# A change to a kernel

A Trainium2 kernel in raw Bass. Each change is traced through the code before it is run; then its result is given, and at the end why.

## The inputs

From the reference program:

~~~python
D_MODEL = 1024
BATCH = 1
SEQ = 1024
DEPTH = 1
DEC_BATCH = 1
DEC_SEQ = 64
PAST_LEN = 128
CHUNK = 64
EPS = 1e-6
A_HEADS = 8
A_HEAD_DIM = 64
A_WIDTH = A_HEADS * A_HEAD_DIM
BAND_CHUNKS = 8
BAND_PAST = BAND_CHUNKS * CHUNK
BAND_LEN = BAND_PAST + CHUNK
REL_CLIP = 128
MASK_VALUE = -1e30
R_HEADS = 4
R_KEY_DIM = 128
R_VAL_DIM = 128
R_QK_WIDTH = R_HEADS * R_KEY_DIM
R_V_WIDTH = R_HEADS * R_VAL_DIM
ROPE_BASE = 10000.0
P_HEADS = 8
P_KEYS = 128
P_EXPERTS = P_KEYS * P_KEYS
P_QUERY_DIM = 256
P_HALF = P_QUERY_DIM // 2
P_TOPK = 16
P_TOKEN_BLOCK = 128
IN_SIZES = (A_WIDTH, A_WIDTH, A_WIDTH, R_QK_WIDTH, R_QK_WIDTH, R_V_WIDTH, R_V_WIDTH, D_MODEL, D_MODEL)
IN_WIDTH = sum(IN_SIZES)
kernel_name = "streaming_band_attn_retention_peer"
_drawn_inputs = setup_inputs
def setup_inputs(seed: int = 0) -> dict:
    key = jax.random.key(seed)
    ks = jax.random.split(key, 20)
    f32 = jnp.float32
    def nrm(k, shape, scale):
        return jax.random.normal(k, shape, f32) * scale
    rows = min(BAND_PAST, PAST_LEN)
    return {
        "x_prompt": nrm(ks[0], (BATCH, SEQ, D_MODEL), 1.0),
        "x_sample": nrm(ks[1], (DEC_BATCH, DEC_SEQ, D_MODEL), 1.0),
        "cache_attn_k": nrm(ks[2], (DEPTH, DEC_BATCH, rows, A_HEADS, A_HEAD_DIM), 1.0),
        "cache_attn_v": nrm(ks[3], (DEPTH, DEC_BATCH, rows, A_HEADS, A_HEAD_DIM), 1.0),
        "state_retention": nrm(ks[4], (DEPTH, DEC_BATCH, R_HEADS, R_KEY_DIM, R_VAL_DIM), 0.5),
        "mix_norm_g": 1.0 + nrm(ks[5], (DEPTH, D_MODEL), 0.02),
        "w_in": nrm(ks[6], (DEPTH, D_MODEL, IN_WIDTH), D_MODEL ** -0.5),
        "attn_q_norm_g": 1.0 + nrm(ks[7], (DEPTH, A_HEAD_DIM), 0.02),
        "attn_k_norm_g": 1.0 + nrm(ks[8], (DEPTH, A_HEAD_DIM), 0.02),
        "attn_rel_bias": nrm(ks[9], (DEPTH, A_HEADS, 2 * REL_CLIP + 1), 0.1),
        "ret_out_norm_g": 1.0 + nrm(ks[10], (DEPTH, R_HEADS, R_VAL_DIM), 0.02),
        "w_branch_attn": nrm(ks[11], (DEPTH, A_WIDTH, D_MODEL), A_WIDTH ** -0.5),
        "w_branch_ret": nrm(ks[12], (DEPTH, R_V_WIDTH, D_MODEL), R_V_WIDTH ** -0.5),
        "w_out": nrm(ks[13], (DEPTH, D_MODEL, D_MODEL), D_MODEL ** -0.5),
        "ffn_norm_g": 1.0 + nrm(ks[14], (DEPTH, D_MODEL), 0.02),
        "peer_w_query": nrm(ks[15], (DEPTH, D_MODEL, P_HEADS * P_QUERY_DIM), D_MODEL ** -0.5),
        "peer_sub_keys": nrm(ks[16], (DEPTH, P_HEADS, 2, P_KEYS, P_HALF), P_HALF ** -0.5),
        "peer_expert_u": nrm(ks[17], (DEPTH, P_EXPERTS, D_MODEL), D_MODEL ** -0.5),
        "peer_expert_v": nrm(ks[18], (DEPTH, P_EXPERTS, D_MODEL), P_HEADS ** -0.5),
    }
def setup_inputs(seed=0):
    import zlib
    import numpy as np
    out = dict(_drawn_inputs(seed))
    spreads = {}
    factors = {'attn_q_norm_g': 8.0,
     'attn_k_norm_g': 2.981,
     'attn_rel_bias': 3.928,
     'ret_out_norm_g': 3.522,
     'cache_attn_k': 8.0,
     'cache_attn_v': 8.0,
     'ffn_norm_g': 3.274}
    for name, (base, spread) in spreads.items():
        noise = np.random.default_rng([zlib.crc32(name.encode()), seed]).standard_normal(out[name].shape)
        drawn = base * np.exp(spread * noise) if base else spread * noise
        out[name] = jnp.asarray(drawn.astype(out[name].dtype))
    for name, factor in factors.items():
        out[name] = (out[name] * factor).astype(out[name].dtype)
    return out
~~~

## The kernel

This version passes the check below. Parts that the changes do not touch are left out, as marked.

~~~python
import math
from contextlib import ExitStack
import numpy as np
import concourse.bass as bass
from concourse import mybir
F32 = mybir.dt.float32
BF16 = mybir.dt.bfloat16
F32R = mybir.dt.float32r
U32 = mybir.dt.uint32
ALU = mybir.AluOpType
ACT = mybir.ActivationFunctionType
AX = mybir.AxisListType
P = 128
D = 1024
KD = D // P
SEQ, DEC, PAST = 1024, 64, 128
NP = SEQ // P
NT = NP + 1
TOK = SEQ + DEC
TPAD = NT * P
EPS = 1e-6
AH, AD = 8, 64
AW = AH * AD
BAND = 512
BT = BAND // P
CLIP = 128
MASK = -1e30
RH, RD = 4, 128
RW = RH * RD
ZW = 3 * AW + 4 * RW + 2 * D
O_A, O_R, O_G = 0, 3 * AW, 3 * AW + 4 * RW
KSCALE = float(RD) ** -0.5
PH, PK, TOPK = 8, 128, 16
HC = 2 * PH
SLOTS = PH * TOPK
LOWEST = -3.0e38
CHUNK = 64
NS = 3
N0 = NS * P
HS = 64
S0 = N0 + HS
TD = TOK - S0
NTD = TD // P
def at(start, size):
    return slice(start, start + size) if isinstance(start, int) else bass.ds(start, size)
def after(eng, sem, value):
    if not isinstance(value, int) or value > 0:
        eng.wait_ge(sem, value)
def across(row, parts=P):
    return bass.AP(row.tensor, row.offset, [[0, parts]] + [list(x) for x in row.ap])
class Stage:
    def __init__(self, nc, name):
        self.nc, self.name, self.ctx, self.sems = nc, name, ExitStack(), []
    def __enter__(self):
        self.ctx.__enter__()
        return self
    def __exit__(self, *e):
        self.ctx.__exit__(*e)
        self.nc.clear_and_free_semaphores(self.sems)
        self.nc.all_engine_barrier()
    def sb(self, name, shape, dt=F32):
        return self.ctx.enter_context(self.nc.sbuf_tensor(f"{self.name}_{name}", shape, dt))
    def pb(self, name, shape):
        return self.ctx.enter_context(self.nc.psum_tensor(f"{self.name}_{name}", shape, F32))
    def sem(self, name):
        self.sems.append(self.nc.alloc_semaphore(name=f"{self.name}_{name}"))
        return self.sems[-1]
    def block(self):
        return self.ctx.enter_context(self.nc.Block())
def project(nc, d):
    NB = ZW // 512
    GR = 3
    GN = NT // GR
    with Stage(nc, "prj") as s:
        x = s.sb("x", [P, 2, GN, D])
        gain = s.sb("gain", [P, D])
        ident = s.sb("ident", [P, P])
        half = s.sb("half", [P, GN])
        ms = s.sb("ms", [P, NT])
        rs = s.sb("rs", [P, NT])
# ... lines 81 to 97 left out
        CH = KD // 2
# ... lines 99 to 103 left out
            def load(b):
                for c in range(CH):
                    after(sp, w_lo_ready, CH * b + c - 1)
                    sp.dma_start(w_raw[:, c % 2, :, :], w_v[:, 2 * c:2 * c + 2, at(b * 512, 512)]).then_inc(w_in[c % 2], 16)
            def load_x(g):
                after(sp, h_ready, GN * (g - 1))
                sp.dma_start(x[:, g % 2, :, :], d["x"].rearrange("(n p) c -> p n c", p=P)[:, GN * g:GN * g + GN, :]
                             ).then_inc(x_in[g], 16)
# ... lines 112 to 120 left out
        def _(pool):
            nc.gpsimd.memset(half[:, :], -0.5).then_inc(half_set, 1)
            pool.wait_ge(half_set, 1)
            for g in range(GR):
                pool.wait_ge(mean_ready, g + 1)
                nc.gpsimd.tensor_tensor(rs[:, GN * g:GN * g + GN], ms[:, GN * g:GN * g + GN], half[:, :], ALU.pow).then_inc(rs_ready, 1)
        @block.scalar
        def _(act):
            z_v = d["z"].rearrange("(n p) c -> p n c", p=P)
            def squares(g):
                act.wait_ge(x_in[g], 16)
                for i in range(GN * g, GN * g + GN):
                    after(act, squared, i)
                    nc.scalar.activation(sq, x[:, g % 2, i - GN * g, :], ACT.Square, accum_out=ms[:, i:i + 1]).then_inc(squared, 1)
            def high_h(g):
                for u in range(2 * GN):
                    i, c = GN * g + u // 2, u % 2
                    act.wait_ge(turned, 2 * i + c + 1)
                    nc.scalar.copy(hT[0][:, 4 * c:4 * c + 4, i * P:(i + 1) * P],
                                   tp[:, u % 3, :].rearrange("p (k t) -> p k t", k=4)).then_inc(hT_hi_ready, 1)
            def high_w(b, slot, chunks=range(CH)):
                for c in chunks:
                    act.wait_ge(w_in[c % 2], 32 * b + 16 * (c // 2) + 16)
                    after(act, z_ready, NT * (b - 1))
                    nc.scalar.copy(w_hi[:, slot, 2 * c:2 * c + 2, :], w_raw[:, c % 2, :, :]).then_inc(w_hi_ready, 1)
            def out(b, tiles):
                for i in tiles:
                    act.wait_ge(z_ready, NT * b + i + 1)
                    after(act, z_stored[i // GN], 16 * b)
                    nc.scalar.copy(zo[:, i, :], zp[:, bank(i), :]).then_inc(z_out, 1)
                    if i % GN == GN - 1:
                        act.wait_ge(z_out, NT * b + i + 1)
                        act.dma_start(z_v[:, i - GN + 1:i + 1, at(b * 512, 512)],
                                      zo[:, i - GN + 1:i + 1, :]).then_inc(z_stored[i // GN], 16)
            def step(b, slot, last=False):
                out(b, range(0, 3))
                if not last:
                    high_w(b + 1, 1 - slot, (0, 1))
                out(b, range(3, 5))
                if not last:
                    high_w(b + 1, 1 - slot, (2, 3))
                out(b, range(5, NT))
# ... lines 163 to 181 left out
        def _(dve):
            V = nc.vector
            def norm(g):
                dve.wait_ge(squared, GN * g + GN)
                V.tensor_scalar(ms[:, GN * g:GN * g + GN], ms[:, GN * g:GN * g + GN], 1.0 / D, EPS, ALU.mult, ALU.add
                                ).then_inc(mean_ready, 1)
                dve.wait_ge(rs_ready, g + 1)
                for u in range(GN):
                    i = GN * g + u
                    after(dve, turned, 2 * (i - GN) + 2)
                    V.scalar_tensor_tensor(out=h[:, u, :], in0=x[:, g % 2, u, :], scalar=rs[:, i:i + 1], in1=gain[:, :],
                                           op0=ALU.mult, op1=ALU.mult).then_inc(h_ready, 1)
            def low_h(g):
                for u in range(2 * GN):
                    i, c = GN * g + u // 2, u % 2
                    dve.wait_ge(hT_hi_ready, 2 * i + c + 1)
                    V.tensor_tensor(hT[1][:, 4 * c:4 * c + 4, i * P:(i + 1) * P], tp[:, u % 3, :].rearrange("p (k t) -> p k t", k=4),
                                    hT[0][:, 4 * c:4 * c + 4, i * P:(i + 1) * P].bitcast(F32), ALU.subtract).then_inc(hT_lo_ready, 1)
            def low_w(b, slot):
                for c in range(CH):
                    dve.wait_ge(w_hi_ready, CH * b + c + 1)
                    V.tensor_tensor(w_lo[:, slot, 2 * c:2 * c + 2, :], w_raw[:, c % 2, :, :],
                                    w_hi[:, slot, 2 * c:2 * c + 2, :].bitcast(F32), ALU.subtract).then_inc(w_lo_ready, 1)
# ... lines 205 to 221 left out
            def turn(g):
                for u in range(2 * GN):
                    i, c = GN * g + u // 2, u % 2
                    pe.wait_ge(h_ready, i + 1)
                    after(pe, hT_lo_ready, 2 * i + c - 2)
                    for k in range(4):
                        last = nc.tensor.transpose(tp[:, u % 3, k * P:(k + 1) * P],
                                                   h[:, u // 2, (4 * c + k) * P:(4 * c + k + 1) * P], ident[:, :])
                    last.then_inc(turned, 1)
# ... lines 231 to 253 left out
def gammas():
    return [1.0 - 2.0 ** (-5.0 - h) for h in range(RH)]
def mix(nc, d):
    with Stage(nc, "mix") as s:
# ... lines 258 to 291 left out
        tT = s.sb("tT", [P, KD, P])
        half = s.sb("half", [P, 16])
        qk_ms, qk_rs = s.sb("qk_ms", [P, 16]), s.sb("qk_rs", [P, 16])
        r_ms, r_rs = s.sb("r_ms", [P, RH]), s.sb("r_rs", [P, RH])
        f_ms, f_rs = s.sb("f_ms", [P, 1]), s.sb("f_rs", [P, 1])
        neg_max, den, rden = s.sb("neg_max", [P, AH]), s.sb("den", [P, AH]), s.sb("rden", [P, AH])
        S = s.pb("S", [P, 2, 1024])
        X = s.pb("X", [P, 3, 512])
        M = s.pb("M", [P, 512])
        heads4 = lambda ap: ap.rearrange("p (h e) -> p h e", h=RH)
        four = lambda ap: ap.rearrange("p (k t) -> p k t", k=4)
        BW = (BT + 1) * P
# ... lines 304 to 331 left out
        def steps(eng, step):
            for i in range(BT):
                step(i, i)
            with eng.Fori(BT, NP - 1) as i:
                step(i, BT)
            step(NP - 1, BT)
            step(NP, 1)
            step(NP + 1, 0)
            step(NP + 2, 0)
        def has(i):
            return not isinstance(i, int) or 0 <= i < NT
        def sample(i):
            return isinstance(i, int) and i == NP
        KEPT = NP - 1 - 2
        def keeps(i):
            return not isinstance(i, int) or i < KEPT
        def width(i, past):
            return P + DEC if sample(i) else (past + 1) * P
# ... lines 350 to 354 left out
            def load_z(m):
                after(sp, qk_squared, m)
                after(sp, qk_scaled, m)
                after(sp, v_ready, m)
                sp.dma_start(za[:, :], d["z"][at(m * P, P), O_A:O_R]).then_inc(za_in, 16)
                after(sp, rotated, m)
                sp.dma_start(zqk[:, :], d["z"][at(m * P, P), O_R:O_R + 2 * RW]).then_inc(zqk_in, 16)
                sp.dma_start(cs[:, :, :], d["cs"][at(m * P, P), :, :]).then_inc(zqk_in, 16)
            def load_vg(m):
                after(sp, update_ready, m)
                after(sp, r_silu, m)
                sp.dma_start(zvg[:, :], d["z"][at(m * P, P), O_R + 2 * RW:O_G]).then_inc(zvg_in, 16)
# ... lines 367 to 435 left out
        def _(pool):
            nc.gpsimd.memset(half[:, :], -0.5).then_inc(halves_set, 1)
            pool.wait_ge(halves_set, 1)
            def prepare(m):
                slot = 1 if sample(m) else m
                pool.wait_ge(za_in, 16 * m + 16)
                after(pool, h2_turned, 2 * (m - 2))
                if keeps(m - 3):
                    after(pool, h2_kept, 16 * (m - 2))
                nc.gpsimd.tensor_tensor(sq[:, :], za[:, 0:2 * AW], za[:, 0:2 * AW], ALU.mult).then_inc(qk_squared, 1)
                nc.gpsimd.tensor_copy(vals[:, slot, :], za[:, 2 * AW:3 * AW]).then_inc(v_ready, 1)
                pool.wait_ge(qk_mean, m + 1)
                nc.gpsimd.tensor_tensor(qk_rs[:, :], qk_ms[:, :], half[:, :], ALU.pow).then_inc(qk_rs_ready, 1)
            def rotary(m):
                pool.wait_ge(zqk_in, 32 * m + 32)
# ... lines 451 to 465 left out
            def step(i, past):
# ... lines 467 to 482 left out
                if has(i):
                    pool.wait_ge(r_mean, i + 1)
                    nc.gpsimd.tensor_tensor(r_rs[:, :], r_ms[:, :], half[:, 0:RH], ALU.pow).then_inc(r_rs_ready, 1)
                if has(i - 1):
                    pool.wait_ge(f_mean, i)
                    nc.gpsimd.tensor_tensor(f_rs[:, :], f_ms[:, :], half[:, 0:1], ALU.pow).then_inc(f_rs_ready, 1)
            nc.gpsimd.memset(qpad[:, :, :], 0.0).then_inc(zeros_set, 1)
            nc.gpsimd.memset(state[:, 0, :, :], 0.0).then_inc(zeros_set, 1)
# ... lines 491 to 495 left out
        def _(act):
# ... lines 497 to 508 left out
            def swish_gate(m):
                act.wait_ge(zvg_in, 16 * m + 16)
                after(act, r_ready, m)
                nc.scalar.activation(r_gate[:, :], zvg[:, RW:2 * RW], ACT.Sigmoid).then_inc(r_gate_in, 1)
            def step(i, past):
                def exp(h):
                    if has(i) and h < AH:
                        W = width(i, past)
                        act.wait_ge(softmax_in, AH * i + h + 1)
                        if h == 0:
                            after(act, den_ready, i)
                        nc.scalar.activation(sc[:, h % 2, 0:W], sc[:, h % 2, 0:W], ACT.Exp, scale=-1.0,
                                             bias=neg_max[:, h:h + 1], accum_out=den[:, h:h + 1]).then_inc(p_ready, 1)
                def probs_out(h):
                    if has(i):
                        act.wait_ge(p_turned, AH * i + h + 1)
                        after(act, o_ready, AH * i + h - 1)
                        if sample(i):
                            nc.scalar.copy(pT[:, h % 2, 0, :], S[:, h % 2, 0:P])
                            nc.scalar.copy(pT[0:DEC, h % 2, 1, :], S[0:DEC, h % 2, P:2 * P]).then_inc(p_out, 1)
                        else:
                            nc.scalar.copy(pT[:, h % 2, 0:past + 1, :].rearrange("p k t -> p (k t)"),
                                           S[:, h % 2, 0:(past + 1) * P]).then_inc(p_out, 1)
# ... lines 532 to 584 left out
        def _(dve):
            V = nc.vector
            def norms_mean(m):
                dve.wait_ge(qk_squared, m + 1)
                V.tensor_reduce(qk_ms[:, :], sq[:, :].rearrange("p (h e) -> p h e", e=AD), AX.X, ALU.add).then_inc(qk_summed, 1)
                dve.wait_ge(qk_summed, m + 1)
                V.tensor_scalar(qk_ms[:, :], qk_ms[:, :], 1.0 / AD, EPS, ALU.mult, ALU.add).then_inc(qk_mean, 1)
# ... lines 592 to 605 left out
            def step(i, past):
                st = 1 if sample(i) else 0
                b0 = (BT - past) * P
                def softmax(h):
                    if has(i):
                        W = width(i, past)
                        dve.wait_ge(scores_ready, AH * i + h + 1)
                        after(dve, p_turned, AH * i + h - 1)
                        V.memset(mark[:, h:h + 1], 0.0)
                        V.tensor_tensor_reduce(out=sc[:, h % 2, 0:W], in0=S[:, h % 2, 0:W], in1=bias8[:, h, b0:b0 + W],
                                               scale=-float(AD) ** -0.5, scalar=-LOWEST, op0=ALU.add, op1=ALU.min,
                                               accum_out=neg_max[:, h:h + 1]).then_inc(softmax_in, 1)
                def gate(n):
                    if has(i - 1):
                        dve.wait_ge(gates_ready, i)
                        dve.wait_ge(branch_ready, 4 * (i - 1) + n + 1)
                        V.tensor_tensor(zg[:, n * 512:(n + 1) * 512], zg[:, n * 512:(n + 1) * 512], X[:, (2, 0, 1, 2)[n], :],
                                        ALU.mult).then_inc(gated, 1)
# ... lines 624 to 709 left out
        def _(pe):
            def mm(out, a, b, start=True, stop=True):
                return nc.tensor.matmul(out, a, b, start=start, stop=stop)
            def turn(bank, src):
                for k in range(4):
                    last = nc.tensor.transpose(X[:, bank, k * P:(k + 1) * P], src(k), ident[:, :])
                return last
            def turn_q(m):
                if sample(m):
                    pe.wait_ge(m_out, 2 * (m - 1))
                    pe.wait_ge(cache_in, 32)
                    turn(1, lambda k: qk[:, AW + k * P:AW + (k + 1) * P]).then_inc(cache_turned, 1)
                    pe.wait_ge(keys_ready, m + 1)
                pe.wait_ge(qk_ready, m + 1)
                after(pe, m_out, 2 * (m - 1))
                turn(1, lambda k: qk[:, k * P:(k + 1) * P]).then_inc(q_turned, 1)
            def turn_k(m):
                pe.wait_ge(q_padded, 2 * m + 2)
                turn(1, lambda k: qk[:, AW + k * P:AW + (k + 1) * P]).then_inc(k_turned, 1)
            def turn_ret(m):
                pe.wait_ge(rotated, m + 1)
                after(pe, x2_ready, 2 * (m - 1) - 1)
                turn(2, lambda k: rot[:, k, :]).then_inc(rq_turned, 1)
                after(pe, x2_ready, 2 * (m - 1))
                turn(0, lambda k: rot[:, RH + k, :]).then_inc(rk_turned, 1)
            def step(i, past):
# ... lines 736 to 738 left out
                def scores(h):
                    if has(i) and h < AH:
                        W = width(i, past)
                        after(pe, p_out, AH * i + h - 1)
                        last = mm(S[:, h % 2, 0:min(W, 512)], qpad[:, h, :], keysT[:, h // 2, at(first, min(W, 512))])
                        if W > 512:
                            last = mm(S[:, h % 2, 512:W], qpad[:, h, :], keysT[:, h // 2, at(first + 512, W - 512)])
                        last.then_inc(scores_ready, 1)
                def turn_probs(h):
                    if has(i):
                        pe.wait_ge(p_ready, AH * i + h + 1)
                        for k in range(n_keys):
                            w_ = DEC if sample(i) and k == 1 else P
                            last = nc.tensor.transpose(S[0:w_, h % 2, k * P:(k + 1) * P], sc[:, h % 2, k * P:k * P + w_], ident[:, :])
                        last.then_inc(p_turned, 1)
# ... lines 754 to 765 left out
                def inner_products():
                    pe.wait_ge(rq_ready, i + 1)
                    pe.wait_ge(rk_ready, i + 1)
                    for h in range(RH):
                        last = mm(X[:, 0, h * P:(h + 1) * P], rkT[:, h, :], rqT[:, h, :])
                    last.then_inc(inner_ready, 1)
                def retention():
                    pe.wait_ge(inner_scaled, i + 1)
                    pe.wait_ge(rqd_ready, i + 1)
                    pe.wait_ge(zvg_in, 16 * i + 16)
                    after(pe, state_ready, RH * i)
                    for h in range(RH):
                        mm(X[:, 0, h * RD:(h + 1) * RD], inner[:, h, :], zvg[:, h * RD:(h + 1) * RD], stop=False)
                        last = mm(X[:, 0, h * RD:(h + 1) * RD], rqdT[:, h, :], state[:, st, h, :], start=False)
                    last.then_inc(ret_ready, 1)
                def update():
                    pe.wait_ge(k_decayed, i + 1)
                    if has(i - 1):
                        pe.wait_ge(r_out, i)
                    for h in range(RH):
                        last = mm(X[:, 1, h * RD:(h + 1) * RD], rot[:, RH + h, :], zvg[:, h * RD:(h + 1) * RD])
                    last.then_inc(update_ready, 1)
# ... lines 788 to 822 left out
                def project_half(n):
                    if has(i - 1):
                        if isinstance(i, int) and i == 1 and n == 0:
                            pe.wait_ge(w_o_in, 16)
                        pe.wait_ge(m_out, 2 * (i - 1) + 2)
                        for k in range(KD):
                            last = mm(X[:, (2, 0)[n], :], tT[:, k, :], w_o[:, k, n * 512:(n + 1) * 512],
                                      start=(k == 0), stop=(k == KD - 1))
                        last.then_inc(proj_ready, 1)
# ... lines 832 to 898 left out
def route(nc, d):
    COVER = ((0, 0, 1, 16), (16, 1, 3, 8), (40, 4, 4, 4), (56, 8, 8, 1))
    assert all(any(a0 <= a < a0 + n and (a + 1) * (w + 1) > TOPK for _, a0, n, w in COVER) for a in range(TOPK))
    CANDS = 64
    GROUPS = ((0,), (1, 2), (3, 4), (5, 6), (7, 8))
    GT = 2
    GW = GT * P
    def beside(t):
        g = next(n for n, tiles in enumerate(GROUPS) if t in tiles)
        u, n = t - GROUPS[g][0], len(GROUPS[g])
        return g, u, range(HC * u // n, HC * (u + 1) // n) if g + 1 < len(GROUPS) else ()
    with Stage(nc, "rt") as s:
# ... lines 911 to 986 left out
            def queries_out(g, part):
                for hc in part:
                    act.wait_ge(q_ready, HC * g + hc + 1)
                    n = len(GROUPS[g]) * P
                    nc.scalar.copy(qT[:, g % 2, hc, 0:n], qp[:, hc % 3, 0:n]).then_inc(q_out, 1)
            def exp(t):
                act.wait_ge(shifted, t + 1)
                nc.scalar.activation(shift[:, :, :], shift[:, :, :], ACT.Exp).then_inc(expd, 1)
# ... lines 995 to 1026 left out
        def _(dve):
            V = nc.vector
# ... lines 1029 to 1033 left out
            def take_wait():
                V.memset(mark[:, :], 0.0)
# ... lines 1036 to 1128 left out
            def numbers(t):
                dve.wait_ge(decoded, t + 1)
                after(dve, kept, 32 * t)
                V.scalar_tensor_tensor(out=eid[:, :], in0=out[:, 0, :], scalar=float(PK), in1=out[:, 1, :],
                                       op0=ALU.mult, op1=ALU.add).then_inc(eid_ready, 1)
# ... lines 1134 to 1175 left out
            def turn(t):
                if t < NS:
                    return
                pe.wait_ge(out_ready, t + 1)
                pe.wait_ge(decoded, t + 1)
                after(pe, outT_ready, t - NS)
                for c in range(3):
                    last = nc.tensor.transpose(tp[:, c * P:(c + 1) * P], out[:, c, :], ident[:, :])
                last.then_inc(out_turned, 1)
# ... lines 1185 to 1193 left out
def spread(nc, d):
    B = 8
    BANKS = 4
    with Stage(nc, "spr") as s:
# ... lines 1198 to 1210 left out
        spread_ready, g_out = s.sem("spread_ready"), s.sem("g_out")
        g_stored = [s.sem("g_stored0"), s.sem("g_stored1")]
        FREE = 2
        block = s.block()
        def tiles(eng, body):
            with eng.Fori(0, NTD // 2) as pair:
                body(2 * pair, 0, pair, P)
                body(2 * pair + 1, 1, pair, P)
            body(NTD - 1, 0, NTD // 2, P)
        def steps(t, n):
            return enumerate([t * (P // B) + q for q in range(n // B)])
        @block.sync
        def _(sp):
            sp.dma_start(rt[:, :, :], d["route"]).then_inc(rt_in, 16)
            sp.sem_inc(g_stored[0], 16)
            sp.sem_inc(g_stored[1], 16)
            def body(t, slot, pair, n):
                sp.wait_ge(g_out, t * (P // B) + n // B + BANKS)
                sp.dma_start(d["gates"].rearrange("j i t -> i j t")[:, :, at(t * P, n)],
                             g[:, slot, :, 0:n]).then_inc(g_stored[slot], 16)
            tiles(sp, body)
            sp.wait_ge(g_stored[0], 16 * (NTD // 2) + 32)
            sp.wait_ge(g_stored[1], 16 * (NTD // 2) + 16)
        @block.gpsimd
        def _(pool):
            nc.gpsimd.iota(iota[:, :], [[1, P]], base=0, channel_multiplier=0,
                           allow_small_or_imprecise_dtypes=True).then_inc(iota_set, 1)
        @block.vector
        def _(dve):
            dve.wait_ge(iota_set, 1)
            nc.vector.tensor_copy(iotas[:, :, :], iota[:, :].rearrange("p (k o) -> p k o", o=1).broadcast_to([P, P, B])
                                  ).then_inc(tables, 1)
            dve.wait_ge(rt_in, 16)
            nc.vector.tensor_copy(place[:, :, :], rt[:, 0:2, :]).then_inc(tables, 1)
            dve.wait_ge(tables, 2)
            def body(t, slot, pair, n):
                for q, step in steps(t, n):
                    tok = t * P + q * B
                    number = lambda c: place[:, c, at(tok, B)].rearrange("p (o b) -> p o b", o=1).broadcast_to([P, P, B])
                    nc.vector.tensor_tensor(hot_j[:, q % 2, :, :], iotas[:, :, :], number(1), ALU.is_equal).then_inc(hot_j_ready, 1)
                    dve.wait_ge(rows_ready, step + 1)
                    nc.vector.tensor_tensor(hot_i[:, q % 2, :, :], iotas[:, :, :], number(0), ALU.is_equal).then_inc(hot_i_ready, 1)
                    dve.wait_ge(hot_j_ready, step + 1)
                    dve.wait_ge(spread_ready, step + 1)
                    nc.vector.tensor_tensor(cols[:, q % 2, :, :], hot_j[:, q % 2, :, :].rearrange("p k b -> p b k"),
                                            rt[:, 2, at(tok, B)].rearrange("p (b o) -> p b o", o=1).broadcast_to([P, B, P]),
                                            ALU.mult).then_inc(cols_ready, 1)
            tiles(dve, body)
        @block.tensor
        def _(pe):
            pe.sem_inc(spread_ready, FREE)
            def body(t, slot, pair, n):
                for q, step in steps(t, n):
                    pe.wait_ge(rows_ready, step + 1 + FREE)
                    pe.wait_ge(cols_ready, step + 1)
                    pe.wait_ge(g_out, step + 1)
                    for b in range(B):
                        last = nc.tensor.matmul(gp[:, q % BANKS, b * P:(b + 1) * P], rows[:, q % 2, b, :], cols[:, q % 2, b, :],
                                                start=True, stop=True)
                    last.then_inc(spread_ready, 1)
            tiles(pe, body)
        @block.scalar
        def _(act):
            act.sem_inc(rows_ready, FREE)
            act.sem_inc(g_out, BANKS)
            def body(t, slot, pair, n):
                act.wait_ge(g_stored[slot], 16 * pair + 16)
                def copy_rows(q, step):
                    act.wait_ge(hot_i_ready, step + 1)
                    act.wait_ge(spread_ready, step + 1)
                    nc.scalar.copy(rows[:, q % 2, :, :], hot_i[:, q % 2, :, :].rearrange("p k b -> p b k")).then_inc(rows_ready, 1)
                def gates_out(q, step):
                    act.wait_ge(spread_ready, step + 1 + FREE)
                    nc.scalar.copy(g[:, slot, :, at(q * B, B)],
                                   gp[:, q % BANKS, :].rearrange("p (t j) -> p j t", t=B)).then_inc(g_out, 1)
                for q, step in steps(t, n):
                    copy_rows(q, step)
                    if q:
                        gates_out(q - 1, step - 1)
                gates_out(q, step)
            tiles(act, body)
def experts(nc, d):
    NQ = PK // 2
    NG = 2
    GW = TD // NG
    ND = 2 * NTD
    RING = 8
    PARTS = ((NS, SLOTS // 2),) + tuple((t, SLOTS) for t in range(NS))
    NP_ = len(PARTS)
    PHASES = 2 * NP_
    START = [sum(PARTS[r % NP_][1] for r in range(p)) for p in range(PHASES + 1)]
    PICKS = START[NP_]
    FIRST = [-(-NQ * n // START[PHASES]) for n in START]
    BETWEEN = (1, 2, 1, 2, 1, 2, 2, 1, 2, 1)
    LATE = (0, 0, 2, 2, 2, 2, 2, 2, 2, 1)
    UPS = 2 * NG * KD
    def phase_of(q):
        return max(p for p in range(PHASES) if FIRST[p] <= q)
    def picks_of(q):
        p = phase_of(q)
        n, i, many = FIRST[p + 1] - FIRST[p], q - FIRST[p], PARTS[p % NP_][1]
        return range(START[p] + many * i // n, START[p] + many * (i + 1) // n)
    def column(n):
        p = max(p for p in range(PHASES) if START[p] <= n)
        return PARTS[p % NP_][0] * SLOTS + n - START[p]
    assert all(len(picks_of(q)) <= sum(LATE if q in FIRST[1:] else BETWEEN) for q in range(NQ))
    with Stage(nc, "exp") as s:
        h2 = [s.sb("h2_hi", [P, KD, TD], F32R), s.sb("h2_lo", [P, KD, TD], F32R)]
        acc = s.sb("acc", [P, NTD, D])
        u_raw = s.sb("u_raw", [P, 2, KD * P])
        v_raw = s.sb("v_raw", [P, 2, D])
        u = [s.sb("u_hi", [P, 2, KD * P], F32R), s.sb("u_lo", [P, 2, KD * P], F32R)]
        v = [s.sb("v_hi", [P, 4, D], F32R), s.sb("v_lo", [P, 4, D], F32R)]
        gt = s.sb("gt", [P, 2, TD])
        am = [s.sb("am_hi", [P, 2, 2, TD], F32R), s.sb("am_lo", [P, 2, 2, TD], F32R)]
        ring = s.sb("ring", [P, RING, D])
        own = s.sb("own", [P, 2, D])
        eid = s.sb("eid", [P, PICKS], U32)
        gate = s.sb("gate", [P, PICKS])
        dot = s.sb("dot", [P, PICKS])
        up = s.pb("up", [P, NG, 512])
        now = s.pb("now", [P, D])
        vp = s.pb("vp", [P, 4, 512])
        staged = acc[:, :, :].rearrange("p a b -> p (a b)").rearrange("p (k t) -> p k t", k=KD)
        names = """h2_in0 h2_in1 h2_in2 h2_in3 h2_hi_ready h2_lo_ready acc_in u_in0 u_in1 v_in0 v_in1 g_in0 g_in1
            u_hi_ready u_lo_ready v_hi_ready v_lo_ready up_ready gelu_ready prod_ready am_hi_ready am_lo_ready
            down_ready added y_stored eid_in gate_in own_in0 own_in1 taken dot_gelu weighed now_set now_out
            half_zeroed half_ready own_stored""".split()
        (h2_in0, h2_in1, h2_in2, h2_in3, h2_hi_ready, h2_lo_ready, acc_in, u_in0, u_in1, v_in0, v_in1, g_in0, g_in1,
         u_hi_ready, u_lo_ready, v_hi_ready, v_lo_ready, up_ready, gelu_ready, prod_ready, am_hi_ready, am_lo_ready,
         down_ready, added, y_stored, eid_in, gate_in, own_in0, own_in1, taken, dot_gelu, weighed, now_set, now_out,
         half_zeroed, half_ready, own_stored) = [s.sem(n) for n in names]
        u_in, v_in, g_in, own_in = (u_in0, u_in1), (v_in0, v_in1), (g_in0, g_in1), (own_in0, own_in1)
        h2_in = (h2_in0, h2_in1, h2_in2, h2_in3)
        row_in = [s.sem(f"row_in{r}") for r in range(RING)]
        block = s.block()
        def cols(g):
            return slice(g * GW, g * GW + GW)
        def own_loaded(p):
            return 16 * (p // 2 + 1) + (16 if p % 2 == 0 else 0)
        def load_picks(eng, out, src, sem):
            eng.dma_start(out[:, 0:N0].rearrange("p (t s) -> p t s", s=SLOTS),
                          src[0:NS, :, :].rearrange("t p s -> p t s")).then_inc(sem, 16)
            for c in range(2):
                eng.dma_start(out[HS * c:HS * c + HS, N0:PICKS], src[NS, 0:HS, HS * c:HS * c + HS]).then_inc(sem, 16)
        @block.sync
        def _(sp):
            load_picks(sp, eid, d["eid"], eid_in)
            for c in range(2):
                sp.dma_start(own[HS * c:HS * c + HS, 0, :], d["h2"][N0:N0 + HS, :]).then_inc(own_in[0], 16)
            def load(j, slot):
                after(sp, u_lo_ready, j - 1)
                sp.dma_start(u_raw[:, slot, :], d["u"][at(j, 1), :, :].rearrange("o p n -> p (o n)")).then_inc(u_in[slot], 16)
                after(sp, v_lo_ready, j - 1)
                sp.dma_start(v_raw[:, slot, :], d["v"].rearrange("(i j) e -> j i e", j=PK)[at(j, 1), :, :]
                             .rearrange("o i e -> i (o e)")).then_inc(v_in[slot], 16)
                after(sp, prod_ready, NG * j - 2)
                sp.dma_start(gt[:, slot, :], d["gates"][at(j, 1), :, :].rearrange("o i t -> i (o t)")).then_inc(g_in[slot], 16)
            load(0, 0)
            sp.dma_start(own[:, 1, :], d["h2"][0:P, :]).then_inc(own_in[1], 16)
            load(1, 1)
            load_picks(sp, gate, d["gate"], gate_in)
            sp.wait_ge(h2_lo_ready, KD)
            sp.dma_start(acc[:, :, :], d["x2"][S0:TOK, :].rearrange("(t p) e -> p t e", p=P)).then_inc(acc_in, 16)
            with sp.Fori(1, NQ) as q:
                load(2 * q, 0)
                load(2 * q + 1, 1)
            for t in range(NTD):
                sp.wait_ge(added, ND * (NQ - 1) + 2 * t + 2)
                if t < NTD - 1:
                    sp.dma_start(d["yp"][S0 + t * P:S0 + t * P + P, :], acc[:, t, :]).then_inc(y_stored, 16)
                else:
                    sp.dma_start(d["yp"][S0 + t * P:SEQ, :], acc[0:P - DEC, t, :]).then_inc(y_stored, 16)
                    sp.dma_start(d["ys"][:, :], acc[P - DEC:P, t, :]).then_inc(y_stored, 16)
            sp.wait_ge(y_stored, 16 * NTD + 16)
        @block.gpsimd
        def _(pool):
            def split_u(j):
                pool.wait_ge(u_hi_ready, j + 1)
                nc.gpsimd.tensor_tensor(u[1][:, j % 2, :], u_raw[:, j % 2, :], u[0][:, j % 2, :].bitcast(F32),
                                        ALU.subtract).then_inc(u_lo_ready, 1)
            def split_v(j):
                pool.wait_ge(v_hi_ready, j + 1)
                nc.gpsimd.tensor_tensor(v[1][:, j % 4, :], v_raw[:, j % 2, :], v[0][:, j % 4, :].bitcast(F32),
                                        ALU.subtract).then_inc(v_lo_ready, 1)
            def fetch(n):
                if n >= 2 * PICKS:
                    return
                after(pool, taken, n - RING + 1)
                c = column(n)
                nc.gpsimd.indirect_dma_start(
                    out=ring[:, n % RING, :], out_offset=None, in_=d["u_rows"] if n < PICKS else d["v"],
                    in_offset=bass.IndirectOffsetOnAxis(ap=eid[:, c:c + 1], axis=0)).then_inc(row_in[n % RING], 16)
            pool.wait_ge(eid_in, 48)
            for n in range(RING):
                fetch(n)
            split_u(0)
            for q in range(NQ):
                ahead = [n + RING for n in picks_of(q)]
                split_u(2 * q + 1)
                for n in ahead[0:4]:
                    fetch(n)
                split_v(2 * q)
                for n in ahead[4:7]:
                    fetch(n)
                if q + 1 < NQ:
                    split_u(2 * q + 2)
                for n in ahead[7:11]:
                    fetch(n)
                split_v(2 * q + 1)
                for n in ahead[11:]:
                    fetch(n)
                if q == FIRST[NP_ - 1] + 1:
                    pool.wait_ge(now_set, NP_ - 1)
                    pool.wait_ge(v_lo_ready, 2 * q + 2)
                    nc.gpsimd.memset(own[HS:P, 0, :], 0.0).then_inc(half_zeroed, 1)
                    pool.wait_ge(half_zeroed, 1)
        @block.scalar
        def _(act):
            h2_v = d["h2T"].rearrange("(k p) t -> p k t", p=P)
            for k in range(0, KD, 2):
                act.dma_start(staged[:, k:k + 2, :], h2_v[:, k:k + 2, S0:TOK]).then_inc(h2_in[k // 2], 16)
            for k in range(KD):
                act.wait_ge(h2_in[k // 2], 16)
                nc.scalar.copy(h2[0][:, k, :], staged[:, k, :]).then_inc(h2_hi_ready, 1)
            def high_u(j, o, q):
                act.wait_ge(u_in[o], 16 * q + 16)
                after(act, up_ready, NG * j - 2)
                nc.scalar.copy(u[0][:, o, :], u_raw[:, o, :]).then_inc(u_hi_ready, 1)
            def high_v(j, slot, q):
                act.wait_ge(v_in[slot % 2], 16 * q + 16)
                after(act, down_ready, ND * (q - 1))
                nc.scalar.copy(v[0][:, slot, :], v_raw[:, slot % 2, :]).then_inc(v_hi_ready, 1)
            def gelu(j, g):
                act.wait_ge(up_ready, NG * j + g + 1)
                nc.scalar.activation(up[:, g, 0:GW], up[:, g, 0:GW], ACT.Gelu).then_inc(gelu_ready, 1)
            def high_am(j, g, half, o, q):
                act.wait_ge(prod_ready, NG * j + g + 1)
                after(act, down_ready, ND * (q - 1))
                nc.scalar.copy(am[0][:, half, o, cols(g)], up[:, g, 0:GW]).then_inc(am_hi_ready, 1)
            def turn_over(q):
                p = phase_of(q)
                if q == FIRST[p] and p:
                    act.wait_ge(taken, START[p])
                    if p < NP_:
                        act.wait_ge(own_in[p % 2], own_loaded(p))
                        nc.scalar.copy(now[:, :], own[:, p % 2, :]).then_inc(now_set, 1)
                    elif p == NP_:
                        nc.scalar.activation(dot[:, :], dot[:, :], ACT.Gelu).then_inc(dot_gelu, 1)
                    elif p == NP_ + 1:
                        nc.scalar.copy(own[0:HS, 0, :], now[HS:P, :]).then_inc(now_out, 1)
                    else:
                        nc.scalar.copy(own[:, (p - 1) % 2, :], now[:, :]).then_inc(now_out, 1)
                if q == FIRST[p] + 1 and p == NP_ + 1:
                    act.wait_ge(half_ready, 1)
                    act.dma_start(d["yp"][N0:S0, :], own[0:HS, 0, :]).then_inc(own_stored, 16)
                elif q == FIRST[p] + 1 and p > NP_ + 1:
                    store(p - 1)
                elif q == FIRST[p] + 3 and 1 <= p < PHASES - 1:
                    r, t = p + 1, PARTS[(p + 1) % NP_][0]
                    if r <= NP_ + 1:
                        act.wait_ge(now_set, r - 1)
                    else:
                        act.wait_ge(own_stored, 16 * (r - NP_ - 1))
                    rows = P if t < NS else HS
                    act.dma_start(own[0:rows, r % 2, :], d["h2" if r < NP_ else "x2"][t * P:t * P + rows, :]
                                  ).then_inc(own_in[r % 2], 16)
            def store(p):
                t = PARTS[p % NP_][0]
                act.wait_ge(now_out, p - NP_ + 1)
                act.dma_start(d["yp"][t * P:t * P + P, :], own[:, p % 2, :]).then_inc(own_stored, 16)
            def step(q, half, first=False, next_u=True):
                if not first:
                    gelu(2 * q - 1, 1)
                    turn_over(q)
                high_u(2 * q + 1, 1, q)
                if not first:
                    high_am(2 * q - 1, 1, 1 - half, 1, q - 1)
                high_v(2 * q, 2 * half, q)
                gelu(2 * q, 0)
                high_am(2 * q, 0, half, 0, q)
                gelu(2 * q, 1)
                if next_u:
                    high_u(2 * q + 2, 0, q + 1)
                high_am(2 * q, 1, half, 0, q)
                gelu(2 * q + 1, 0)
                high_v(2 * q + 1, 2 * half + 1, q)
                high_am(2 * q + 1, 0, half, 1, q)
            high_u(0, 0, 0)
            act.wait_ge(own_in[0], 32)
            nc.scalar.copy(now[:, :], own[:, 0, :]).then_inc(now_set, 1)
            for q in range(NQ):
                step(q, q % 2, first=q == 0, next_u=q < NQ - 1)
            gelu(PK - 1, 1)
            high_am(PK - 1, 1, 1, 1, NQ - 1)
            act.wait_ge(taken, 2 * PICKS)
            nc.scalar.copy(own[:, (PHASES - 1) % 2, :], now[:, :]).then_inc(now_out, 1)
            store(PHASES - 1)
            act.wait_ge(own_stored, 16 * NP_)
        @block.vector
        def _(dve):
            V = nc.vector
            for k in range(KD):
                dve.wait_ge(h2_hi_ready, k + 1)
                V.tensor_tensor(h2[1][:, k, :], staged[:, k, :], h2[0][:, k, :].bitcast(F32), ALU.subtract).then_inc(h2_lo_ready, 1)
            def product(j, g):
                if g == 0:
                    dve.wait_ge(g_in[j % 2], 16 * (j // 2) + 16)
                dve.wait_ge(gelu_ready, NG * j + g + 1)
                V.tensor_tensor(up[:, g, 0:GW], up[:, g, 0:GW], gt[:, j % 2, cols(g)], ALU.mult).then_inc(prod_ready, 1)
            def low_am(j, g):
                dve.wait_ge(am_hi_ready, NG * j + g + 1)
                half, o = j // 2 % 2, j % 2
                V.tensor_tensor(am[1][:, half, o, cols(g)], up[:, g, 0:GW], am[0][:, half, o, cols(g)].bitcast(F32), ALU.subtract
                                ).then_inc(am_lo_ready, 1)
            def add(q, m):
                n = ND * (q - 1) + m
                t, c = m // 2, slice(m % 2 * 512, m % 2 * 512 + 512)
                if n == 0:
                    dve.wait_ge(acc_in, 16)
                dve.wait_ge(down_ready, n + 1)
                V.tensor_tensor(acc[:, t, c], acc[:, t, c], vp[:, n % 4, :], ALU.add).then_inc(added, 1)
            def begin(p):
                if p < NP_:
                    dve.wait_ge(now_set, p + 1)
                    return
                if p == NP_:
                    dve.wait_ge(half_zeroed, 1)
                else:
                    dve.wait_ge(now_out, p - NP_)
                if p == NP_ + 1:
                    V.tensor_tensor(own[0:HS, 0, :], own[0:HS, 0, :], now[0:HS, :], ALU.add).then_inc(half_ready, 1)
                    dve.wait_ge(half_ready, 1)
                dve.wait_ge(own_in[p % 2], own_loaded(p))
            def pick(n):
                r, c = n % RING, column(n)
                dve.wait_ge(row_in[r], 16 * (n // RING) + 16)
                if n in START:
                    begin(START.index(n))
                if n < PICKS:
                    V.tensor_tensor_reduce(out=ring[:, r, :], in0=now[:, :], in1=ring[:, r, :], scale=1.0, scalar=0.0,
                                           op0=ALU.mult, op1=ALU.add, accum_out=dot[:, c:c + 1]).then_inc(taken, 1)
                elif n in START:
                    V.scalar_tensor_tensor(out=now[:, :], in0=ring[:, r, :], scalar=dot[:, c:c + 1],
                                           in1=own[:, START.index(n) % 2, :], op0=ALU.mult, op1=ALU.add).then_inc(taken, 1)
                else:
                    dve.wait_ge(taken, n)
                    V.scalar_tensor_tensor(out=now[:, :], in0=ring[:, r, :], scalar=dot[:, c:c + 1], in1=now[:, :],
                                           op0=ALU.mult, op1=ALU.add).then_inc(taken, 1)
            def weigh():
                dve.wait_ge(gate_in, 48)
                dve.wait_ge(dot_gelu, 1)
                V.tensor_tensor(dot[:, :], dot[:, :], gate[:, :], ALU.mult).then_inc(weighed, 1)
                dve.wait_ge(weighed, 1)
            for q in range(NQ):
                left = list(picks_of(q))
                for m in range(ND):
                    if q:
                        add(q, m)
                    if m == 2:
                        product(2 * q, 0)
                    elif m == 4:
                        product(2 * q, 1)
                    elif m == 7:
                        product(2 * q + 1, 0)
                    elif m == 9:
                        product(2 * q + 1, 1)
                    if q == FIRST[NP_] and m == 1:
                        weigh()
                    for _ in range((LATE if q in FIRST[1:] else BETWEEN)[m]):
                        if left:
                            pick(left.pop(0))
                    if m == 0 and q:
                        low_am(2 * q - 1, 1)
                    elif m == 2:
                        low_am(2 * q, 0)
                    elif m == 5:
                        low_am(2 * q, 1)
                    elif m == 7:
                        low_am(2 * q + 1, 0)
            for m in range(ND):
                add(NQ, m)
                if m == 0:
                    low_am(PK - 1, 1)
        @block.tensor
        def _(pe):
            passes = ((0, 0), (0, 1), (1, 0))
            def up_part(q, w):
                o, g, k = w // (NG * KD), w // KD % NG, w % KD
                j = 2 * q + o
                if k == 0:
                    if g == 0:
                        pe.wait_ge(u_lo_ready, j + 1)
                    after(pe, am_lo_ready, NG * j + g - 1)
                if isinstance(q, int) and q == 0 and w < KD:
                    pe.wait_ge(h2_lo_ready, k + 1)
                for n, (a, b) in enumerate(passes):
                    last = nc.tensor.matmul(up[:, g, 0:GW], u[a][:, o, k * P:(k + 1) * P], h2[b][:, k, cols(g)],
                                            start=(k == 0 and n == 0), stop=(k == KD - 1 and n == 2))
                if k == KD - 1:
                    last.then_inc(up_ready, 1)
            def down_part(q, half, m):
                t, c = m // 2, slice(m % 2 * 512, m % 2 * 512 + 512)
                bank = (2 * (1 - half) + m) % 4
                if m == 0:
                    pe.wait_ge(v_lo_ready, 2 * q)
                    pe.wait_ge(am_lo_ready, 4 * q - 1)
                if m == 4:
                    pe.wait_ge(am_lo_ready, 4 * q)
                after(pe, added, ND * (q - 1) + m - 3)
                for o in range(2):
                    for n, (a, b) in enumerate(passes):
                        last = nc.tensor.matmul(vp[:, bank, :], am[b][:, 1 - half, o, t * P:t * P + P],
                                                v[a][:, 2 * (1 - half) + o, c], start=(o == 0 and n == 0), stop=(o == 1 and n == 2))
                last.then_inc(down_ready, 1)
            def step(q, half, up_=True, down=True):
                for m in range(ND):
                    if up_:
                        for w in range(UPS * m // ND, UPS * (m + 1) // ND):
                            up_part(q, w)
                    if down:
                        down_part(q, half, m)
            step(0, 0, down=False)
            step(1, 1)
            with pe.Fori(1, NQ // 2) as pair:
                step(2 * pair, 0)
                step(2 * pair + 1, 1)
            step(NQ, 0, up_=False)
def consts():
    f = np.float32
    half = RD // 2
    pos = np.concatenate([np.arange(SEQ), PAST + np.arange(DEC), np.zeros(TPAD - TOK)]).astype(f)
    inv = f(10000.0) ** (-np.arange(half, dtype=f) / f(half))
    ang = pos[:, None] * inv[None, :]
    g = np.array([1.0 - 2.0 ** (-5.0 - h) for h in range(RH)])
    m, l = np.arange(P)[:, None], np.arange(P)[None, :]
    decay = np.where((l >= m)[:, None, :], g[None, :, None] ** np.maximum(l - m, 0)[:, None, :], 0.0)
    q_dec = np.broadcast_to(g[None, :, None] ** (np.arange(P) + 1.0)[None, None, :], (P, RH, P))
    j = np.arange(P)[:, None]
    k_dec = np.stack([g ** (P - 1.0 - j) * KSCALE,
                      np.where(j < DEC, g ** np.maximum(DEC - 1.0 - j, 0), 0.0) * KSCALE], axis=1)
    return {"ident": np.eye(P, dtype=f), "flip": np.eye(P, dtype=f)[::-1], "cs": np.stack([np.cos(ang), np.sin(ang)], axis=1),
            "decay": decay.astype(f), "q_dec": q_dec.astype(f), "k_dec": k_dec.astype(f)}
def layout(a):
    rel = np.pad(a["attn_rel_bias"][0], ((0, 0), (BAND + P - 1 - CLIP, BAND + P - 1 - CLIP)), mode="edge")[:, ::-1]
    rel = rel[:, :P - 1 + BAND + P]
    u = a["peer_expert_u"][0].reshape(PK, PK, KD, P)
    return {
        "x": np.concatenate([a["x_prompt"][0], a["x_sample"][0], np.zeros((TPAD - TOK, D), np.float32)]),
        "ck": a["cache_attn_k"][0, 0].reshape(P, AW), "cv": a["cache_attn_v"][0, 0].reshape(P, AW),
        "state": a["state_retention"][0, 0], "mix_g": a["mix_norm_g"][0], "w_in": a["w_in"][0],
        "q_g": a["attn_q_norm_g"][0], "k_g": a["attn_k_norm_g"][0], "rel": rel,
        "r_g": a["ret_out_norm_g"][0].reshape(RW), "w_a": a["w_branch_attn"][0], "w_r": a["w_branch_ret"][0],
        "w_o": a["w_out"][0], "f_g": a["ffn_norm_g"][0], "w_q": a["peer_w_query"][0],
        "keys": a["peer_sub_keys"][0].reshape(HC, PK, P).transpose(2, 0, 1),
        "u": u.transpose(1, 3, 2, 0).reshape(PK, P, KD * PK), "u_rows": a["peer_expert_u"][0],
        "v": a["peer_expert_v"][0],
    }
def program(nc, d):
    for name, shape in (("z", (TPAD, ZW)), ("x2", (TPAD, D)), ("h2T", (D, TPAD)), ("route", (P, 3, NTD * P)),
                        ("gates", (PK, PK, TD)), ("h2", (TPAD, D)), ("gate", (NS + 1, P, SLOTS))):
        d[name] = nc.dram_tensor(f"scratch_{name}", shape, F32, kind="Internal").ap()
    d["eid"] = nc.dram_tensor("scratch_eid", (NS + 1, P, SLOTS), U32, kind="Internal").ap()
    project(nc, d)
    mix(nc, d)
    route(nc, d)
    spread(nc, d)
    experts(nc, d)
OUTPUTS = {"yp": ((SEQ, D), (1, SEQ, D)), "ys": ((DEC, D), (1, DEC, D)),
           "nkp": ((BAND, AW), (1, 1, BAND, AH, AD)), "nvp": ((BAND, AW), (1, 1, BAND, AH, AD)),
           "nsp": ((RH, RD, RD), (1, 1, RH, RD, RD)),
           "nks": ((DEC, AW), (1, 1, DEC, AH, AD)), "nvs": ((DEC, AW), (1, 1, DEC, AH, AD)),
           "nss": ((RH, RD, RD), (1, 1, RH, RD, RD))}
def kernel(**inputs):
    import concourse.bacc as bacc
    from concourse.bass_utils import run_bass_kernel_spmd
    nc = bacc.Bacc("TRN2", target_bir_lowering=False, num_devices=1)
    arrays, d = {}, {}
    for name, a in {**consts(), **layout({k: np.asarray(v) for k, v in inputs.items()})}.items():
        arrays[f"in_{name}"] = np.ascontiguousarray(a)
        d[name] = nc.dram_tensor(f"in_{name}", a.shape, mybir.dt.from_np(a.dtype), kind="ExternalInput").ap()
    for name, (shape, _) in OUTPUTS.items():
        d[name] = nc.dram_tensor(f"out_{name}", shape, F32, kind="ExternalOutput").ap()
    program(nc, d)
    r = run_bass_kernel_spmd(nc, [arrays], core_ids=[0])
    return tuple(r.results[0][f"out_{name}"].reshape(shape) for name, (_, shape) in OUTPUTS.items())
~~~

## The check

Each version is built for the chip and then run in the instruction-level simulator with its race detector on. The run must end, and the outputs must be finite and agree with the reference within bounds. A version can fail by a data race, a semaphore race, a deadlock, NaN or inf, wrong values, a read of memory that it has not written, or a refusal by the build. The simulator fills memory that was never written with NaN and refuses most reads of bytes that still belong to an earlier tile.

## Change 1, to the kernel above

~~~diff
--- before.py
+++ after.py
@@ -1408,21 +1408,21 @@
             for q in range(NQ):
                 ahead = [n + RING for n in picks_of(q)]
                 split_u(2 * q + 1)
-                for n in ahead[0:4]:
+                for n in ahead[0:3]:
                     fetch(n)
                 split_v(2 * q)
-                for n in ahead[4:7]:
+                for n in ahead[3:7]:
+                    fetch(n)
+                split_v(2 * q + 1)
+                for n in ahead[7:9]:
                     fetch(n)
                 if q + 1 < NQ:
                     split_u(2 * q + 2)
-                for n in ahead[7:11]:
-                    fetch(n)
-                split_v(2 * q + 1)
-                for n in ahead[11:]:
+                for n in ahead[9:]:
                     fetch(n)
                 if q == FIRST[NP_ - 1] + 1:
                     pool.wait_ge(now_set, NP_ - 1)
-                    pool.wait_ge(v_lo_ready, 2 * q + 2)
+                    pool.wait_ge(u_lo_ready, 2 * q + 3)
                     nc.gpsimd.memset(own[HS:P, 0, :], 0.0).then_inc(half_zeroed, 1)
                     pool.wait_ge(half_zeroed, 1)
         @block.scalar
@@ -1489,12 +1489,12 @@
                 high_v(2 * q, 2 * half, q)
                 gelu(2 * q, 0)
                 high_am(2 * q, 0, half, 0, q)
+                high_v(2 * q + 1, 2 * half + 1, q)
                 gelu(2 * q, 1)
                 if next_u:
                     high_u(2 * q + 2, 0, q + 1)
                 high_am(2 * q, 1, half, 0, q)
                 gelu(2 * q + 1, 0)
-                high_v(2 * q + 1, 2 * half + 1, q)
                 high_am(2 * q + 1, 0, half, 1, q)
             high_u(0, 0, 0)
             act.wait_ge(own_in[0], 32)
~~~

### Trace

1. Hunks.
- Pool loop: the fetch groups become 0:3, 3:7, 7:9, 9:. `split_v(2q+1)` moves before `split_u(2q+2)`. Touches ring, eid, u_raw, v_raw, u[0], u[1], v[0], v[1], row_in, taken, u/v_hi_ready and u/v_lo_ready.
- Pool memset of `own[HS:P,0]`: the wait becomes `u_lo_ready >= 2q+3`.
- ACT step: `high_v(2q+1)` moves up to follow `high_am(2q,0)`. Touches v_raw slot 1, v[0] slot 2·half+1, v_in[1], down_ready and v_hi_ready.

2. Constants. TD=1088−448=640, NTD=5, ND=10, UPS=32. PARTS sizes are 64,128,128,128, so PICKS=448. START=0,64,192,320,448,512,640,768,896 and FIRST=ceil(64n/896)=0,5,14,23,32,37,46,55,64. A step has at most 15 picks (128/9). The new slices are disjoint, ascending and complete, so every fetch keeps its order and its `taken >= n-RING+1` wait.

3. Counter meaning. Each of u_hi, v_hi, u_lo and v_lo is still incremented in ascending j by one engine, so every count names the same buffer as before.

4. The memset wait, q=FIRST[3]+1=24. u_lo_ready 51 is reached by `split_u(50)`, which is issued in this step since 25<64 and is now the last split. The wait can be met. The readers of own slot 0 are ordered by the unchanged `now_set >= 3`, and the memset touches no split buffer.

5. Can the moved `high_v(2q+1)` race?
- It waits `v_in[1] >= 16q+16` (load 2q+1 landed) and `down_ready >= 10(q-1)`.
- Slot 2(q%2)+1 was last read by the PE down pass of PE step q−1, which reads slot 2(1−half)+o. That pass ends at count 10(q−1), so the PE read is covered.
- Pool's earlier read of that v_hi slot is `split_v(2q-3)`. The reload of v_raw[1] for j=2q+1 waits `v_lo_ready >= 2q`, which covers `split_v(2q-1)` and the splits before it, and ACT waits on that DMA.
- The write to v[1] follows through v_hi_ready.

6. Can load(2q+1) arrive at the earlier point? SP waits in order: prod≥4q−2 in load(2q), which is product(2q−2,1), then u_lo≥2q and v_lo≥2q (`split_v(2q-1)`, pool step q−1). The prod≥4q wait of load(2q+1) comes after its v DMA. All of these belong to step q−1, so nothing in step q is needed.

7. Deadlock trace, general q. Fetch ahead[i] needs pick i of step q done (taken ≥ n+1). Pick i itself was fetched 8 picks earlier. Under BETWEEN the DVE schedule is: m0 p0, low_am(2q−1,1); m1 p1,p2; m2 product(2q,0), p3, low_am(2q,0); m3 p4,p5; m4 product(2q,1), p6; m5 p7,p8, low_am(2q,1); m6 p9,p10; m7 product(2q+1,0), p11, low_am(2q+1,0); m8 p12,p13; m9 product(2q+1,1), p14. Each pool item in turn:
- `split_u(2q+1)` needs high_u(2q+1). Unchanged.
- Fetches 0..2 need p0..p2, and add(q,1) needs down m1, which follows down m0 and its wait for v_lo≥2q from step q−1.
- `split_v(2q)` needs high_v(2q), which waits down≥10(q−1). Already satisfied.
- Fetches 3..6 need p6, hence add(q,4) and product(2q,1), hence gelu(2q,1), which now follows high_v(2q+1). Step 6 shows its load is free. Down m4 follows up parts w<16, all o=0, needing u_lo≥2q+1, and am_lo≥4q from low_am(2q−1,1) at m0.
- `split_v(2q+1)` needs high_v(2q+1), done by then.
- Fetches 7,8 need p8, fetched as ahead[0], and add(q,5). Down m5 follows w=16..18, which need u_lo≥2q+2, given at the top of the step, and am_lo≥4q+1 from low_am(2q,0).
- `split_u(2q+2)` needs high_u(2q+2), after gelu(2q,1), with up_ready≥4q+2 and the u part of load(2q+2). That load waits u_lo≥2q+1 and sits behind prod≥4q, product(2q−1,1) at m9 of step q−1. All earlier.
- Fetches 9.. need up to p14, fetched as ahead[6]. DVE passes product(2q+1,0), which needs gelu(2q+1,0) behind high_u(2q+2) and high_am(2q,1). Neither needs a later pool item.

8. LATE steps (q=5,14,23,32,…). The picks are at m2 p0,p1; m3 p2,p3; m4 p4,p5; m5 p6,p7, before low_am(2q,1); m6 p8,p9; m7 p10,p11; m8 p12,p13; m9 p14.
- `split_v(2q)` waits behind p2 at m3. Who needs v_lo≥2q+1 sooner? Only load(2q+2)'s v part, which is issued after its u DMA, so high_u(2q+2) is free.
- p8 at m6 needs fetch ahead[0], which is done. add(q,6) follows w 19..21. p9 likewise.
- p11 needs ahead[3], behind `split_v(2q)` only.
- `begin` waits now_set/now_out from `turn_over` at the top of the ACT step, unchanged. At q=32, weigh at m1 follows dot_gelu, and half_zeroed came at q=24.
No cycle forms.

9. Ends.
- q=0: load(1,1) has waits of value 0 for u and v, down waits are skipped, and picks number 12. The acc DMA precedes load(2) and needs only h2_lo_ready.
- q=63: no split_u(128). Fetches past 896 return early. v_lo reaches 128, which PE step 64 needs.
- Steps with 12 or 13 picks just shorten ahead[9:].

10. PSUM neighbours. high_v touches only SBUF. Could moving it shift `up` accesses? gelu(2q,1) still waits up_ready, which follows PE's wait on am_lo_ready, and bank g=0 is separate from g=1. The `up` chain stays semaphore-ordered.

11. Weighing. No new operand, space or count mismatch was found. The riskiest new access is the earlier `high_v(2q+1)` write, closed by `after(act, down_ready, ND * (q - 1))` and the `v_in` wait. The version is expected to pass.

Verdict before the run: it passes the check (chance of passing: 90 in 100).

### Result

The version passed the check. It also gave the right result on a Trainium2 chip.

## Why change 1 passed

A near version failed with a data race:

~~~text
RaceCondition: Serialization hazard (Pool instruction with Q7 core 4 writing SBUF partitions 64-79 then Pool instruction with Q7 core 0 writing SBUF partitions 64-79): the earlier instruction is Pool instruction #637 and engine Pool is only synchronized with Pool instructions through #634 when the current instruction issues; two Q7 cores both reading, or both writing, the same 16 SBUF partitions at the same time can corrupt data and hang the Pool engine (seen on trn2 hardware). Make the Pool engine wait for the earlier instruction's completion before it issues the current one.
Earlier instruction:
[cut]
~~~

From that version to this one:

~~~diff
--- before.py
+++ after.py
@@ -1423,5 +1423,5 @@
                 if q == FIRST[NP_ - 1] + 1:
                     pool.wait_ge(now_set, NP_ - 1)
-                    pool.wait_ge(v_lo_ready, 2 * q + 2)
+                    pool.wait_ge(u_lo_ready, 2 * q + 3)
                     nc.gpsimd.memset(own[HS:P, 0, :], 0.0).then_inc(half_zeroed, 1)
                     pool.wait_ge(half_zeroed, 1)
~~~

The weakest spot is `nc.gpsimd.memset(own[HS:P, 0, :], 0.0)` at q = 24 (`FIRST[3] + 1`). The rule comes from the message: two Q7 cores must not write the same 16 SBUF partitions at once, whichever tensors they address. The memset starts at partition 64, so its core 0 writes 64-79. In a split over all 128 partitions, core 4 writes them. The Trainium skill, "GPSIMD Engine Reference", states that consecutive Pool instructions are no barrier between cores. The memset must therefore wait for the last split issued before it.

In the kernel before the change that split was `split_v(2 * q + 1)`, and `v_lo_ready >= 2 * q + 2` protected the memset. After the reorder the last split is `split_u(2 * q + 2)` = `split_u(50)`, which brings `u_lo_ready` to 51. `pool.wait_ge(u_lo_ready, 2 * q + 3)` waits for exactly that, and the `half_zeroed` wait holds back `split_u(51)`.

The near version kept `v_lo_ready >= 50`, which `split_v(49)` meets while `split_u(50)` may still run. Its message shows Pool synchronized through #634 and the earlier writer at #637. These are likely `split_v(49)` and `split_u(50)`, with the two fetches of `ahead[7:9]` between them. The near version on a chip: not run.

The trace in hindsight. The pass was forecast without the reason for the decisive wait. Step 4 counted it correctly (51, from `split_u(50)`, the last split), but tested only whether it could be met. It closed on "the memset touches no split buffer", which is true but does not decide: the hazard is two cores on partitions 64-79. Step 11 named the moved `high_v(2q+1)` as the riskiest access; the near version's run points to the memset. Steps 5 to 9 closed the slot reuse and the deadlock question, and the result settles both. No step rested on left-out lines.

To carry over. When Pool compute instructions are reordered ahead of one whose operand starts at a different partition, check that the wait before it names the completion of whichever compute instruction is now issued last, even if the two share no buffer.
